# A change to a kernel

A Trainium2 kernel in raw Bass. Each change is traced through the code before it is run; then its result is given, and at the end why.

## The inputs

From the reference program:

~~~python
D_MODEL = 1024
BATCH = 1
SEQ = 512
DEPTH = 2
DA_HEADS = 4
DA_QK_DIM = 64
DA_V_DIM = 2 * DA_QK_DIM
DA_QK_WIDTH = DA_HEADS * 2 * DA_QK_DIM
DA_WIDTH = DA_HEADS * DA_V_DIM
ROPE_THETA = 500000.0
ROT_DIM = DA_QK_DIM // 4
Q_BLOCK = 128
HG_HEADS = 4
HG_K_DIM = 128
HG_V_DIM = 128
HG_K_WIDTH = HG_HEADS * HG_K_DIM
HG_V_WIDTH = HG_HEADS * HG_V_DIM
HG_CHUNK = 64
FFN_HIDDEN = -(-8 * D_MODEL // (3 * 256)) * 256
NORM_EPS = 1e-6
IN_SIZES = (DA_QK_WIDTH, DA_QK_WIDTH, DA_WIDTH,
            HG_K_WIDTH, HG_K_WIDTH, HG_K_WIDTH, HG_V_WIDTH, HG_V_WIDTH,
            D_MODEL, D_MODEL)
IN_WIDTH = sum(IN_SIZES)
D_MIX = D_MODEL
HEAD_DIM = 64
D_SC = D_MIX // 4
D_ATT = D_MIX // 2
D_CC = D_MIX // 4
N_Q_HEADS = D_ATT // HEAD_DIM
N_KV_HEADS = 2
GQA_GROUP = N_Q_HEADS // N_KV_HEADS
SC_WIDTH = 3
CC_WIDTH = 31
WINDOW = 128
BLOCK = 128
ROPE_THETA_2 = 10000.0
D_FF = 2816
LN_EPS = 1e-5
ALPHA = (2.0 * DEPTH) ** 0.25
BETA = (8.0 * DEPTH) ** -0.25
def setup_inputs(seed=0):
    out = dict(first_inputs(seed))
    for name, value in second_inputs(seed + 1).items():
        if name != "x":
            out[name + "_2"] = value
    return out
def setup_inputs(seed=0):
    import zlib
    import numpy as np
    out = dict(_drawn_inputs(seed))
    spreads = {}
    factors = {'da_norm': 4.342,
     'hg_norm': 6.102,
     'ffn_norm': 2.739,
     'attn_sink_2': 8.0,
     'cc_conv_b_2': 8.0,
     'cc_ln_g_2': 8.0,
     'cc_ln_b_2': 8.0}
    for name, (base, spread) in spreads.items():
        noise = np.random.default_rng([zlib.crc32(name.encode()), seed]).standard_normal(out[name].shape)
        drawn = base * np.exp(spread * noise) if base else spread * noise
        out[name] = __import__('jax').numpy.asarray(drawn.astype(out[name].dtype))
    for name, factor in factors.items():
        out[name] = (out[name] * factor).astype(out[name].dtype)
    return out
~~~

## The kernel

This version passes the check below. Parts that the changes do not touch are left out, as marked.

~~~python
import math
from contextlib import ExitStack
import numpy as np
import concourse.bass as bass
from concourse import mybir
FP = mybir.dt.float32
FR = mybir.dt.float32r
BF = mybir.dt.bfloat16
U8 = mybir.dt.uint8
I32 = mybir.dt.int32
ALU = mybir.AluOpType
# ... lines 12 to 18 stand in the diff
BIG = 1e30
PCOL = {}
# ... lines 21 to 34 left out
def flat(after):
    out, stack = [], list(after)
# ... lines 37 to 47 left out
class Queue:
    def __init__(self, sem, lat=60.0):
        self.sem = sem
# ... lines 51 to 54 left out
    def do(self, fn, *after, sig=True, cost=70.0):
# ... lines 56 to 62 left out
        self.ops.append((list(waits.items()), fn, self.sem if sig else None, 1))
        if sig:
            self.sem.n += 1
            self.sem.t[self.sem.n] = self.clock + self.lat
            return (self.sem, self.sem.n)
        return None
    def dma(self, out, in_, sem, *after):
        n = 1
        for d in out.shape:
            n *= d
        self.do(lambda e: e.dma_start(out, in_), *after, sig=False, cost=n * 4 / 350.0)
        w, fn, _, _ = self.ops[-1]
        self.ops[-1] = (w, fn, sem, 16)
        sem.n += 16
        sem.t[sem.n] = self.clock + 2000.0
        return (sem, sem.n)
    def last(self):
        return (self.sem, self.sem.n)
    def emit(self, e):
        for waits, fn, sem, inc in self.ops:
# ... lines 83 to 85 left out
            if sem is not None:
                ins.then_inc(sem.h, inc)
class Buf:
    def __init__(self, ap, free=None):
        self.ap = ap
        self.free = free if free is not None else []
class Ring:
    def __init__(self, bufs):
        self.all = list(bufs)
        self.q = list(bufs)
    def pop(self):
        b = min(self.q, key=lambda b: when(b.free))
        self.q.remove(b)
        return b
    def get(self):
# ... lines 101 to 106 stand in the diff
    def renew(self, toks):
        assert len(self.q) == len(self.all), "a buffer is still out"
        for b in self.q:
            b.free = list(toks)
# ... lines 111 to 114 left out
        self.tl = [None] * len(lo)
# ... lines 116 to 123 left out
def build_program(nc, a, stop=None):
    ctx = ExitStack()
    with ctx:
        P = Prog()
        nsem = [0]
        def sem():
            nsem[0] += 1
            return Sem(ctx.enter_context(nc.semaphore(f"s{nsem[0]}")))
        PE, AC, DV, PO = Queue(sem(), 200.0), Queue(sem()), Queue(sem()), Queue(sem())
        SP = Queue(sem())
        base = BASE
        names = [0]
        def at(off, cols, dt=FP, name=None):
            names[0] += 1
            t = nc.alloc_sbuf_tensor_at(f"{name or 'm'}_{names[0]}", [128, cols], dt, offset=base + off)
            return t
        KB = 1024
# ... lines 141 to 146 left out
        def here(cols, dt=FP, size=4, name=None):
            return at(take(cols * size), cols, dt, name)
        prm = here(NPRM, name="prm")
        cst = here(256, name="cst")
        ident, ones = cst[:, 0:128], cst[:, 128:256]
        onesr = here(128, FR, name="onesr")
# ... lines 153 to 165 stand in the diff
        D2_off = take(2048)
        D2 = at(D2_off, 512, FR, "D2")
        NR = 3
        raw = [here(1024, name="raw") for _ in range(NR)]
# ... lines 170 to 172 left out
        X = [at(X_off + 2 * KB * k, 512, name="X") for k in range(8)]
# ... lines 174 to 178 left out
        def big(kb, cols, dt=FP, size=4, name=None):
            o = int(kb * KB)
            assert o + cols * size <= BIGSZ, (name, kb, BIGSZ / KB)
            return at(B0 + o, cols, dt, name)
# ... lines 183 to 189 stand in the diff
                yield b.free
            return b
        def fence():
            return [PE.last(), AC.last(), DV.last(), PO.last()]
# ... lines 194 to 201 left out
        def act(out, in_, func, *after, bias=0.0, scale=1.0, accum=None):
            want = ACT_SET.get(func)
            n = cols_of(out)
            cost = 0.834 * n + (52 if in_psum(in_) else 93) + (93 if accum is not None else 0)
# ... lines 206 to 212 left out
            return AC.do(lambda e: e.activation(out, in_, func, bias=bias, scale=scale, accum_out=accum), *after,
                         cost=cost)
        def tt(out, x, y, op, *after, q=None):
            n = cols_of(out)
            return (q or DV).do(lambda e: e.tensor_tensor(out, x, y, op), *after,
                                cost=68 + n * (2.26 if q is PO else 1.042))
        def ts(out, x, s1, s2, o1, o2, *after, q=None):
            n = cols_of(out)
            cost = 68 + n * (1.18 if q is PO else 1.042 if in_psum(x) else 0.521)
            if s2 is None:
                return (q or DV).do(lambda e: e.tensor_scalar(out, x, s1, None, o1), *after, cost=cost)
            return (q or DV).do(lambda e: e.tensor_scalar(out, x, s1, s2, o1, o2), *after, cost=cost)
# ... lines 225 to 228 left out
        def copy(out, x, *after):
            return DV.do(lambda e: e.tensor_copy(out, x), *after,
                         cost=68 + cols_of(out) * (1.042 if in_psum(x) else 0.521))
# ... lines 232 to 236 left out
        def mm(out, l, r, start, stop, *after, sig=False):
            n = cols_of(out)
            if l.dtype == FP:
                cost = max(4 * 0.4167 * n + 4, 213)
            elif l.dtype == FR:
                cost = 0.4167 * n + 3 if n >= 256 else 216
            else:
                cost = 0.4167 * n + 3
            return PE.do(lambda e: e.matmul(out, l, r, start=start, stop=stop), *after, sig=sig, cost=cost)
        def tr(out, x, *after, sig=False):
            return PE.do(lambda e: e.transpose(out, x, ident), *after, sig=sig, cost=110)
        def mm3(out, Lh, Ll, Rh, Rl, start, stop, *after, sig=False):
            mm(out, Lh, Rh, start, False, *after)
            mm(out, Lh, Rl, False, False)
            return mm(out, Ll, Rh, False, stop, sig=sig)
        V4 = lambda t: t[:, :].rearrange("p (j c) -> p j c", j=4)
        class State:
            pass
# ... lines 255 to 266 stand in the diff
            w, n = chunks[c]
            s = c % NR
            raw_tok[c] = SP.dma(raw[s][:, 0:n], w, s_raw[s], raw_free[s])
        def prep(c):
            w, n = chunks[c]
            s = c % NR
            while c not in raw_tok:
                yield None
            yield [raw_tok[c], done.get(c - NR)]
# ... lines 276 to 287 stand in the diff
                ent[1] = next(ent[0])
            except StopIteration:
# ... lines 290 to 302 left out
        def spawn(g, lst=None):
            lst = side if lst is None else lst
            lst.append([g, None])
            return lst[-1]
# ... lines 307 to 318 left out
        def until(cond):
            while not cond():
                advance()
        def settle():
            until(lambda: not side and not first)
        NS.stuck = 0
        NS.evacs = 0
        NS.evaced = 0
        jobs = []
        def job(chs, nb, evac, before=None):
            ids = []
            for w, n, segs in chs:
                ids.append(len(chunks))
                chunks.append((w, n))
            jobs.append((ids, [c[2] for c in chs], nb, evac, before))
# ... lines 334 to 341 left out
        def run_jobs():
            for ids, segs, nb, evac, before in jobs:
# ... lines 344 to 346 left out
                for c, sg in zip(ids, segs):
# ... lines 348 to 350 left out
                    for i, (k, A, kt, b, st, sp) in enumerate(sg):
# ... lines 352 to 364 left out
                        mm(out, wh, A.hi[kt], st, False, hi_tok[c], A.th[kt], free)
                        mm(out, wh, A.lo[kt], False, False, A.tl[kt])
# ... lines 367 to 374 stand in the diff
        s_c, s_x, s_p, s_q = sem(), [sem() for _ in range(8)], sem(), sem()
        mst = big(20, 896, name="mst")
        posi = big(8, 512, I32, name="posi")
        lamv = big(10, 512, name="lamv")
        wst = big(18, 384, name="wst")
        t_c = SP.dma(prm[:, :], a["prm"], s_c)
        t_c = SP.dma(cst[:, :], a["cst"], s_c)
# ... lines 382 to 393 left out
        def col(name, i, n=1):
            return prm[:, PCOL[name] + i:PCOL[name] + i + n]
        def setup():
# ... lines 397 to 427 left out
            for l in range(2):
                li = 0.8 - 0.6 * math.exp(-0.3 * l)
                t0 = tt(nlam[:, l:l + 1], small[:, 2 * l + 1:2 * l + 2], small[:, 2 * l:2 * l + 1], ALU.subtract, t)
                t_l = ts(nlam[:, l:l + 1], nlam[:, l:l + 1], -li, None, ALU.add, None, t0)
                c0 = PCOL["da_norm"] + 4 * l
# ... lines 433 to 438 stand in the diff
            ang, n1, m1, m2 = [big(k, 512, name="rt") for k in (92, 94, 96, 98)]
            MAGIC = 12582912.0
            t = DV.do(lambda e: e.tensor_copy(ang[:, :], posi[:, :]), NS.t_q, fence())
            t = ts(ang[:, :], ang[:, :], col("invf", 0), None, ALU.mult, None, t, t_c)
# ... lines 443 to 451 left out
            K = 65536.0
# ... lines 453 to 520 left out
        TMP = Ring([Buf(big(84 + 2 * i, 512)) for i in range(4)])
# ... lines 522 to 538 left out
        FT = Ring([Buf(big(o, 512)) for o in (88, 90, 98, 100, 102, 104, 106)])
        H = Acts([t[:, :] for t in Hh], [t[:, :] for t in Hl])
        HP = Acts(H.hi, H.lo)
# ... lines 542 to 898 left out
        s_re = [sem() for _ in range(8)]
        s_sp = sem()
# ... lines 901 to 904 left out
        def in_job(l, n, evac, before=None):
            job([(a["win1"][l, n], 1024, [(k, H, k, 0, k == 0, k == 7) for k in range(8)])], 1, evac, before)
        def first_block(l):
# ... lines 908 to 970 left out
                def bef(h=h, st=st):
                    if h == 0:
                        start_layer()
                    st.free = fence()
# ... lines 975 to 1010 left out
                    def g():
                        if h == 0 and w == 0:
                            while hs[2].last_v is None:
                                yield None
                            for r_ in (QK_r, V_r, E4):
                                r_.renew([hs[2].last_v, hs[2].last_a])
                        if w == 2:
                            yield from da_v(st, b[0], t)
                        else:
                            yield from da_rope(st, w, b[0], t)
# ... lines 1021 to 1069 left out
            for n in range(8):
                def bef(n=n):
                    if n == 0:
                        until(lambda: len(NB.q) == 1)
                        for k in range(8):
                            xtok[k] = SP.dma(X[k][:, :], src[:, 512 * k:512 * k + 512], s_re[k], PE.last(),
                                             NS.oH_free())
                        ln_start()
                def ev(b, t, n=n):
                    xtok[n] = tt(X[n][:, :], X[n][:, :], b[0].ap[:, :], ALU.add, t, xtok[n])
                    banks.put(b[0], xtok[n])
                    prep_x(n, "ffn_norm", 8 * l + n, xtok[n], NS.hfree, NS.sfree)
# ... lines 1082 to 1089 stand in the diff
                s_ = {}
# ... lines 1091 to 1097 stand in the diff
                        x_ = yield from FT.get()
                        if useR:
                            t1 = tt(x_.ap[:, :], b[0].ap[:, :], R[:, :], ALU.mult, t, NS.tR, x_.free)
# ... lines 1101 to 1106 left out
                        s["g"] = x_
                    spawn(g())
                def ev_U(b, t, s=s_, n=n):
# ... lines 1110 to 1116 stand in the diff
                            yield None
                        x_ = s["g"]
                        if isfix:
                            t1 = tt(y_.ap[:, :], y_.ap[:, :], x_.ap[:, :], ALU.mult, t1, s["t"])
# ... lines 1121 to 1135 left out
                def bef(n=n):
                    if n == 0:
                        if before is not None:
                            before()
                        NS.hidfree = fence()
                        FT.renew(NS.hidfree)
                        hid.reset()
                up_job(gu(n, 0), 2 * n, fix, ev_G, bef)
                up_job(gu(n, 1), 2 * n + 1, fix, ev_U)
            for n in range(8):
# ... lines 1146 to 1150 left out
                def bef(n=n):
                    if n == 0:
                        until(lambda: len(FT.q) == len(FT.all))
                        ln_start()
                        NS.spill = []
                job(chs, 1, lambda b, t, n=n: acc(n, b[0], t), bef)
        def ffn_a(l):
# ... lines 1158 to 1165 left out
            ffn(lambda n, u: a["wgu1"][l, 2 * n + u], lambda n: a["wd1"][l, n], acc, True)
        L_m0, L_s1, L_s2, L_sq = [at(M_off + 2048 * i, 512) for i in range(4)]
        L_r = [at(M_off + 2048 * i, 512, FR)[:, :] for i in range(4)]
# ... lines 1169 to 1175 stand in the diff
            HP.reset()
            NS.sfree = fence()
            LN.m0 = LN.s1 = LN.s2 = None
            LN.n = 0
        def ln_acc(n, b, t, scale, name, l, final):
# ... lines 1181 to 1185 left out
            def g(t=t):
                if n == 0:
                    yield [t]
                    s_ = yield from bank()
# ... lines 1190 to 1192 left out
                    banks.put(s_, LN.m0)
                while LN.n != n:
                    yield None
                yield [LN.m0]
# ... lines 1197 to 1210 stand in the diff
                                   ALU.mult, ALU.subtract, th, NS.hfree)
# ... lines 1212 to 1218 stand in the diff
                spawn(ln_finish(name, l, 4.0 * EPS_LN if name != "ln2" else EPS_LN, final), first)
        def ln_finish(name, l, eps, final):
            while LN.n != 8:
# ... lines 1222 to 1248 left out
            tC = yield from spread(c_, rr, L_DC, bc, tc, f)
# ... lines 1250 to 1264 left out
        def true_h(k):
            while HP.nrd[k] < NFIX:
                yield None
            yield [HP.rd[k], xtok[k]]
            th = act(H.hi[k], X[k][:, :], ACT.Copy, xtok[k], HP.rd[k])
# ... lines 1270 to 1312 stand in the diff
            gu, dn = a[f"wgu{which + 1}"], a[f"wd{which + 1}"]
            nm = "ln1" if which == 1 else "ln3"
            begins = which == 1 and l == 0
# ... lines 1316 to 1321 stand in the diff
                    while not NS.R_ready or H.tl[7] is None:
                        yield None
                    for k in range(8):
                        xtok[k] = stt(X[k][:, :], X[k][:, :], col("final_norm", k), R[:, :], ALU.mult, ALU.mult,
                                      xtok[k], NS.tR, H.th[k], H.tl[k])
                        yield [xtok[k]]
# ... lines 1328 to 1330 left out
        MX = Acts([big(2 * i, 512, FR)[:, :] for i in range(8)], [big(16 + 2 * i, 512, FR)[:, :] for i in range(8)])
        q2 = [[big(32 + 4 * i + 2 * j, 512, FR) for j in range(2)] for i in range(4)]
        k2 = [big(o, 512, FR) for o in (48, 50, 103)]
        v2 = [big(52 + 2 * j, 512) for j in range(2)]
        e2 = Ring([Buf(big(56 + 1.5 * i, 384)) for i in range(4)])
        w2 = Ring([Buf(big(62 + 1.5 * i, 384)) for i in range(4)])
        p2 = Ring([Buf((big(68 + 3 * i, 384), big(69.5 + 3 * i, 384))) for i in range(2)])
        up = [big(74 + 2.25 * i, 542) for i in range(4)]
# ... lines 1339 to 1345 stand in the diff
        s_tb = sem()
        def mixer_b(l):
            M = State()
            def before():
# ... lines 1350 to 1357 left out
                for i in range(2):
                    M.tz = PO.do(lambda e, i=i: e.memset(v2[i][:, :], 0.0), f, cost=300)
                if l == 0:
                    SP.dma(C2[:, :], a["tab2"][:, 0:512], s_tb, f)
# ... lines 1362 to 1375 stand in the diff
                if j >= NFIX:
                    banks.put(b, t3)
# ... lines 1378 to 1383 left out
                TM2.put(z, tl)
                out[:] = tl
            def ev_k(b, t):
                M.k = []
# ... lines 1388 to 1394 stand in the diff
                    TM2.put(z, t2)
                    yield [t2]
                    hv = lambda x_, i: x_[:, :].rearrange("p (j h c) -> p j h c", j=4, h=2)[:, :, i, :]
                    t0 = act(hv(v2[0], 0), hv(s_.ap, 0), ACT.Copy, t2, M.tz)
                    t1 = act(hv(v2[1], 1), hv(s_.ap, 1), ACT.Copy, t2, M.tz)
                    M.v = [t0, t1]
                    banks.put(s_, t1)
                spawn(g())
            M.q = [[] for _ in range(4)]
            def unit(p, qt):
                k0, k1 = max(qt - 1, 0), min(qt + 2, 4)
                nk = 128 * (k1 - k0)
                sm = yield from st_ring.get()
# ... lines 1408 to 1414 stand in the diff
                    def window():
                        if qt > 0:
                            mm(b.ap[:, 0:128], identb[:, :], wmask[:, 0:128], False, False, NS.t_wm)
                        if qt < 3:
                            mm(b.ap[:, nk - 128:nk], identb[:, :], wmask[:, 128:256], False, False, NS.t_wm)
                    t = score(b.ap[:, 0:nk], q2[p], k2, c, qs, ks, window, M.q[p], M.k, b.free)
                    bs.append((b, t))
                M.nsc += 1
# ... lines 1423 to 1432 stand in the diff
                    te = act(e_.ap[:, 0:nk], b.ap[:, 0:nk], ACT.Exp, tn, e_.free, bias=ng[:, c:c + 1], scale=0.125,
# ... lines 1434 to 1439 stand in the diff
                t = DV.do(lambda e: e.reciprocal(r_, su), t, cost=81)
                ws = []
# ... lines 1442 to 1449 left out
                for c in range(2):
                    yield [ws[c][1]]
                    b = yield from bank()
                    for j in range(k1 - k0):
                        s_ = slice(128 * j, 128 * j + 128)
# ... lines 1455 to 1463 left out
                for c in range(2):
                    for j in range(k1 - k0):
                        t = mm(b.ap[:, 0:128], v2[c][:, 128 * (k0 + j):128 * (k0 + j) + 128],
                               pt.ap[c][:, 128 * j:128 * j + 128], n_ == 0, n_ == 2 * (k1 - k0) - 1, tp, M.v, b.free,
                               sig=(n_ == 2 * (k1 - k0) - 1))
# ... lines 1469 to 1473 left out
                tl = tt(MX.lo[2 + p][:, qs], b.ap[:, 0:128], MX.hi[2 + p][:, qs].bitcast(FP), ALU.subtract, th, M.f)
                banks.put(b, tl)
                M.att[p] += [th, tl]
# ... lines 1477 to 1489 stand in the diff
                            yield None
            M.v = None
            M.att = [[] for _ in range(4)]
            def ev_q(b, t, p):
                spawn(rope2(b[0], t, split_q, q2[p], M.q[p], 2 if p == 0 else NFIX))
                if p == 0:
                    MX.reset()
                    spawn(units())
# ... lines 1498 to 1504 stand in the diff
                        t1 = act(z.ap[:, :], b[0].ap[:, :], ACT.Sigmoid, t, z.free)
                        banks.put(b[0], t1)
                    M.sg[i] = (z, t1)
                spawn(g())
            def ev_a(b, t, i):
                def g():
                    while M.sg[i] is None:
# ... lines 1512 to 1518 stand in the diff
                        t1 = tt(up[i][:, 15:527], b[0].ap[:, :], z.ap[:, :], ALU.mult, t, tz, M.tz)
                        banks.put(b[0], t1)
                    TM2.put(z, t1)
                    yield from conv(i, t1)
                spawn(g())
# ... lines 1524 to 1530 stand in the diff
                def on_pool():
                    tp = act(cpo[i][:, :], up[i][:, 0:512], ACT.Copy, tu, M.f, scale=cw(0))
                    for k in range(1, NPO):
# ... lines 1534 to 1587 left out
                def g():
                    z = yield from CN.get()
                    t1 = act(z.ap[:, :], b[0].ap[:, :], ACT.Copy, t, z.free)
                    M.sc[i] = (z, t1)
                    banks.put(b[0], t1)
                spawn(g())
            def ev_h(b, t, i):
                def g():
                    while M.sc[i] is None:
                        yield None
                    z, tz = M.sc[i]
                    t1 = tt(up[2 + i][:, 1:513], b[0].ap[:, :], z.ap[:, :], ALU.mult, t, tz, M.tz)
                    banks.put(b[0], t1)
                    cw = lambda k: col("sc_w", 6 * l + 2 * k + i)
                    t2 = ts(z.ap[:, :], up[2 + i][:, 0:512], cw(0), None, ALU.mult, None, t1)
                    for k in (1, 2):
                        yield [t2]
                        t2 = stt(z.ap[:, :], up[2 + i][:, k:k + 512], cw(k), z.ap[:, :], ALU.mult, ALU.add, t2)
                    M.sd[i] = (z, t2)
# ... lines 1607 to 1627 left out
            for i in range(2):
                evs += [(2 + i, lambda b, t, i=i: ev_c(b, t, i)), (4 + i, lambda b, t, i=i: ev_h(b, t, i)),
# ... lines 1630 to 1644 stand in the diff
                  ("b1ln1", lambda: ffn_b(1, 1)), ("b1ln2", lambda: mixer_b(1)), ("b1ln3", lambda: ffn_b(1, 2))]
        for name, f in stages:
# ... lines 1647 to 1654 left out
        s_o = sem()
# ... lines 1656 to 1659 left out
        def _(e):
# ... lines 1661 to 1663 left out
        def _(e):
            AC.emit(e)
        @block.vector
        def _(e):
# ... lines 1668 to 1676 left out
BASE = (SCRATCH + 97 + 31) // 32 * 32
LIMIT = 229344
def host(inputs):
    f = lambda n: np.asarray(inputs[n])
    col = lambda v: np.ascontiguousarray(v.reshape(-1, 128).T)
    gb = lambda n: np.stack([f(n + "_g_2").reshape(16, 128), f(n + "_b_2").reshape(16, 128)], axis=1)
# ... lines 1683 to 1702 left out
    c8 = lambda w: np.ascontiguousarray(w.reshape(2, 8, 128, -1, 128).transpose(0, 3, 2, 1, 4)).reshape(2, -1, 128, 1024)
    c4 = lambda w: w.reshape(2, 4, 128, 8, 128).transpose(0, 3, 2, 1, 4)
    gu = lambda g, u: np.ascontiguousarray(np.stack([c8(g), c8(u)], axis=2)).reshape(2, 44, 128, 1024)
    dn = lambda w: np.ascontiguousarray(w.reshape(2, 22, 128, 8, 128).transpose(0, 3, 2, 1, 4)).reshape(2, 8, 128, 2816)
# ... lines 1707 to 1714 left out
    win2 = f("w_in_2")[:, :, cols_]
    wout2 = f("w_out_2")[:, rows_, :]
    inv2 = (10000.0 ** (-np.arange(32, dtype=np.float32) / np.float32(32))).astype(np.float32)
    ang = np.arange(512, dtype=np.float32)[None, :] * inv2[np.tile(hd, 2) % 32][:, None]
    sg2 = np.where(np.arange(128) % 32 < 16, -1.0, 1.0)[:, None]
# ... lines 1720 to 1728 stand in the diff
        "lam": np.ascontiguousarray(f("da_lambda").reshape(1, 512)),
        "cst": np.ascontiguousarray(cst), "msk": np.ascontiguousarray(msk),
        "win1": c8(f("w_in")),
# ... lines 1732 to 1740 stand in the diff
    import concourse.bacc as bacc
    from concourse.bass_utils import run_bass_kernel_spmd as run
# ... lines 1743 to 1751 left out
~~~

## The check

Each version is built for the chip and then run in the instruction-level simulator with its race detector on. The run must end, and the outputs must be finite and agree with the reference within bounds. A version can fail by a data race, a semaphore race, a deadlock, NaN or inf, wrong values, a read of memory that it has not written, or a refusal by the build. The simulator fills memory that was never written with NaN and refuses most reads of bytes that still belong to an earlier tile.

## Change 1, to the kernel above

~~~diff
--- before.py
+++ after.py
@@ -12,7 +12,14 @@
 ACT = mybir.ActivationFunctionType
 AX = mybir.AxisListType
 T = 512
+NFIX = 4
 DEPTH = 2
+HOLD = 2
+NPO = 20
+LN_DV = ((6, 7), (7,))
+LN_DV2 = ((1, 2, 3, 4, 5, 7), (7,))
+POOL_LO = (0, 1, 2, 3, 4)
+POOL_MX = range(0, 16, 2)
 EPS_RMS = 1e-6
 EPS_LN = 1e-5
 ALPHA = (2.0 * DEPTH) ** 0.25
@@ -101,6 +108,10 @@
         while not self.q:
             yield None
         return self.pop()
+    def get2(self):
+        while len(self.q) < 2:
+            yield None
+        return self.pop(), self.pop()
     def put(self, buf, *toks):
         buf.free = list(toks)
         self.q.append(buf)
@@ -153,13 +164,14 @@
         identb = here(128, BF, 2, name="identb")
         wmask = here(256, BF, 2, name="wmask")
         sink = here(16, name="sink")
+        nsink = here(16, name="nsink")
         M_off = take(8 * 1024)
         R = here(512, name="R")
         msk = here(7 * 128, U8, 1, name="msk")
         lbt = here(40, name="lbt")
         nlam = here(8, name="nlam")
         small = here(64, name="small")
-        fxt = here(16, name="fxt")
+        fxt = here(12 * NFIX, name="fxt")
         here4 = [(here(4, FR)[:, :], here(4, FR)[:, :]) for _ in range(2)]
         tabs = [here(512, name=f"tab{i}") for i in range(4)]
         C_t, S_t, RC, RS = tabs
@@ -183,7 +195,7 @@
         ps = [ctx.enter_context(nc.psum_tensor(f"ps{i}", [128, 512], FP)) for i in range(8)]
         banks = Ring([Buf(ps[i]) for i in range(8)])
         def bank():
-            while len(banks.q) < 3:
+            while len(banks.q) < NS.reserve:
                 yield None
             b = banks.pop()
             if when(b.free) > PE.clock:
@@ -255,12 +267,13 @@
         NS = State()
         NS.R_ready = False
         NS.ready = False
+        NS.reserve = 3
         chunks = []
         s_raw = [sem() for _ in range(NR)]
         raw_free = [[] for _ in range(NR)]
         raw_tok = {}
-        fixset = {}
         hi_tok, lo_tok, done = {}, {}, {}
+        on_pool = set()
         def load(c):
             if c >= len(chunks):
                 return
@@ -276,12 +289,9 @@
             hi_tok[c] = act(whi[s][:, 0:n], raw[s][:, 0:n], ACT.Copy, raw_tok[c], done.get(c - NR))
             yield [hi_tok[c]]
             lo_tok[c] = tt(wlo[s][:, 0:n], raw[s][:, 0:n], whi[s][:, 0:n].bitcast(FP), ALU.subtract,
-                           raw_tok[c], hi_tok[c], done.get(c - NR))
+                           raw_tok[c], hi_tok[c], done.get(c - NR), q=PO if c in on_pool else DV)
             raw_free[s] = [hi_tok[c], lo_tok[c]]
-            if c in fixset:
-                fixset[c]["split"] = True
-            else:
-                load(c + NR)
+            load(c + NR)
         first, side = [], []
         def run(lst, ent):
             try:
@@ -367,8 +377,6 @@
                         done[c] = mm(out, wl, A.hi[kt], False, sp, lo_tok[c], sig=True)
                         A.rd[kt] = done[c]
                         A.nrd[kt] += 1
-                        if c in fixset:
-                            fix_weights(c, k)
                 tok = done[ids[-1]]
                 spawn(evac_gen(evac, bks, tok, NS.evacs), first)
                 NS.evacs += 1
@@ -433,6 +441,7 @@
                 t_l = ts(prm[:, c0:c0 + 4], prm[:, c0:c0 + 4], 1.0 - li, None, ALU.mult, None, t_l, t_c)
             NS.t_lam = t_l
             NS.t_wm.append(act(wmask[:, :], wst[:, 0:256], ACT.Copy, NS.t_q))
+            NS.t_ns = ts(nsink[:, :], sink[:, :], -1.0, None, ALU.mult, None, NS.t_q)
             NS.t_msk = copy(msk[:, :], mst[:, :], NS.t_q)
             NS.ready = True
         def tables():
@@ -1082,8 +1091,8 @@
                 job([(a["wo"][l, n], 1024, [(k, mg, k, 0, k == 0, k == 7) for k in range(8)])], 1, ev, bef)
         def up_job(w, j, fix, ev, bef=None):
             A = HP if fix and j < NFIX else H
-            if A is HP:
-                fixset[len(chunks)] = {"j": j, "norm": fix, "split": False}
+            if fix and j in (POOL_MX if fix[0] == 'ln1' else POOL_LO):
+                on_pool.add(len(chunks))
             job([(w, 1024, [(k, A, k, 0, k == 0, k == 7) for k in range(8)])], 1, ev, bef)
         def ffn(gu, dn, acc, useR, before=None, fix=None):
             for n in range(22):
@@ -1091,7 +1100,7 @@
                 def ev_G(b, t, s=s_, n=n):
                     def g():
                         if fix and 2 * n < NFIX:
-                            x_, t1 = yield from fixed(2 * n, b[0], t, FT)
+                            x_, t1 = yield from fixed(fix, 2 * n, b[0], t, FT)
                             s["t"] = act(x_.ap[:, :], x_.ap[:, :], ACT.Silu, t1)
                             s["g"] = x_
                             return
@@ -1110,7 +1119,7 @@
                     def g():
                         isfix = fix and 2 * n + 1 < NFIX
                         if isfix:
-                            y_, t1 = yield from fixed(2 * n + 1, b[0], t, FT)
+                            y_, t1 = yield from fixed(fix, 2 * n + 1, b[0], t, FT)
                         else:
                             y_ = yield from FT.get()
                         while "g" not in s:
@@ -1169,7 +1178,6 @@
         L_DR, L_DC = [L_r[0], L_r[3]], [L_r[1], L_r[2]]
         L_C = RC
         LN = State()
-        NFIX = 4
         def ln_start():
             NS.hfree = PE.last()
             H.reset()
@@ -1197,14 +1205,15 @@
                 t = tt(X[n][:, :], X[n][:, :], L_m0[:, :], ALU.subtract, t, LN.m0)
                 xtok[n] = t
                 yield [t]
-                q = DV if n == 7 else PO
+                on_dv = LN_DV2 if name == "ln2" else LN_DV
+                q1, q2 = (DV if n in on_dv[i] else PO for i in range(2))
                 if not final:
                     th = act(H.hi[n], X[n][:, :], ACT.Copy, t, NS.hfree, scale=col(name, 16 * l + 2 * n))
                 if n == 0:
                     LN.s1 = PO.do(lambda e: e.tensor_copy(L_s1[:, :], X[0][:, :]), t, NS.sfree, cost=1830)
                     LN.s2 = act(L_s2[:, :], X[0][:, :], ACT.Square, t, NS.sfree)
                 else:
-                    LN.s1 = tt(L_s1[:, :], L_s1[:, :], X[n][:, :], ALU.add, t, LN.s1, q=q)
+                    LN.s1 = tt(L_s1[:, :], L_s1[:, :], X[n][:, :], ALU.add, t, LN.s1, q=q1)
                     t1 = act(L_sq[:, :], X[n][:, :], ACT.Square, t, LN.s2, NS.sfree)
                 if not final:
                     HP.tl[n] = stt(H.lo[n], X[n][:, :], col(name, 16 * l + 2 * n), H.hi[n].bitcast(FP),
@@ -1212,7 +1221,7 @@
                     HP.th[n] = th
                 if n:
                     yield [t1]
-                    LN.s2 = tt(L_s2[:, :], L_s2[:, :], L_sq[:, :], ALU.add, t1, LN.s2, q=q)
+                    LN.s2 = tt(L_s2[:, :], L_s2[:, :], L_sq[:, :], ALU.add, t1, LN.s2, q=q2)
                 LN.n += 1
             spawn(g(), first)
             if n == 7:
@@ -1270,43 +1279,54 @@
             yield [th]
             H.tl[k] = tt(H.lo[k], X[k][:, :], H.hi[k].bitcast(FP), ALU.subtract, th, HP.rd[k])
             H.th[k] = th
-        def fix_weights(c, k):
-            d = fixset[c]
-            s_, j = c % NR, d["j"]
-            name, l = d["norm"]
-            if k == 0:
-                until(lambda: len(banks.q) >= 1)
-                d["b"] = banks.pop()
-            b = d["b"]
-            t = mm(b.ap[:, 0:2], raw[s_][:, 128 * k:128 * k + 128], col(name, 16 * l + 2 * k, 2), k == 0, k == 7,
-                   raw_tok[c], b.free, t_c, sig=(k == 7))
-            if k < 7:
-                return
-            def g():
-                yield [t]
-                LN.tfx[j] = act(fxt[:, 2 * j:2 * j + 2], b.ap[:, 0:2], ACT.Copy, t, LN.fxfree[j])
-                banks.put(b, LN.tfx[j])
-                while not d["split"]:
-                    yield None
-                raw_free[s_] = raw_free[s_] + [t]
-                load(c + NR)
-            LN.tfx[j] = None
-            spawn(g(), first)
-        LN.tfx = [None] * 8
-        LN.fxfree = [None] * 8
-        def fixed(j, b, t, ring):
-            z = yield from ring.get()
-            u = yield from ring.get()
-            while LN.tfx[j] is None:
+        FX = Ring([Buf(big(96, 512)), Buf(big(108, 512)), Buf(at(D2_off, 512))])
+        FXG = [big(92, 512), big(94, 512)]
+        NORMS = [("ln1", 0), ("ln2", 0), ("ln3", 0), ("ln1", 1), ("ln2", 1)]
+        s_fx = [sem() for _ in range(4)]
+        fx_tok = {}
+        fx_read = [[] for _ in range(3)]
+        def weight_sums(norm):
+            i = NORMS.index(norm)
+            base = 4 * NFIX * (i % 3)
+            f = [FX.f]
+            for hf in range(2):
+                for p in range(2):
+                    tg = SP.dma(FXG[p][:, :], a["gb"][i, 1024 * p + 512 * hf:1024 * p + 512 * hf + 512]
+                                .unsqueeze(0).broadcast_to([128, 512]), s_fx[3], f)
+                for j in range(NFIX):
+                    z = yield from FX.get()
+                    k = FX.all.index(z)
+                    t = SP.dma(z.ap[:, :], a["wfix"][i, j, :, 512 * hf:512 * hf + 512], s_fx[k], z.free)
+                    yield [t, tg]
+                    b = yield from bank()
+                    t1 = None
+                    for p in range(2):
+                        o = fxt[:, base + 4 * j + 2 * hf + p:base + 4 * j + 2 * hf + p + 1]
+                        t1 = DV.do(lambda e, z=z, b=b, p=p, o=o: e.scalar_tensor_tensor(
+                            out=b.ap[:, :], in0=z.ap[:, :], scalar=1.0, in1=FXG[p][:, :], op0=ALU.mult, op1=ALU.mult,
+                            accum_out=o), t, tg, t1, b.free, fx_read[i % 3], cost=662)
+                    banks.put(b, t1)
+                    FX.put(z, t1)
+                f = [t1]
+            FX.f = f
+            yield [t1]
+            v = fxt[:, base:base + 4 * NFIX].rearrange("p (j h c) -> p j h c", h=2, c=2)
+            fx_tok[norm] = tt(v[:, :, 0, :], v[:, :, 0, :], v[:, :, 1, :], ALU.add, t1)
+        def fixed(norm, j, b, t, ring, two=None):
+            i = NORMS.index(norm)
+            c = 4 * NFIX * (i % 3) + 4 * j
+            while H.tl[7] is None:
                 yield None
+            z, u = two if two else (yield from ring.get2())
             t1 = tt(z.ap[:, :], b.ap[:, :], R[:, :], ALU.mult, t, NS.tR, z.free)
             banks.put(b, t1)
-            t2 = act(u.ap[:, :], L_C[:, :], ACT.Identity, LN.tC, LN.tfx[j], u.free,
-                     scale=fxt[:, 2 * j:2 * j + 1], bias=fxt[:, 2 * j + 1:2 * j + 2])
+            t2 = act(u.ap[:, :], L_C[:, :], ACT.Identity, LN.tC, fx_tok[norm], u.free,
+                     scale=fxt[:, c:c + 1], bias=fxt[:, c + 1:c + 2])
             yield [t2]
-            LN.fxfree[j] = [t2]
+            fx_read[i % 3] = fx_read[i % 3][-NFIX + 1:] + [t2]
             t1 = tt(z.ap[:, :], z.ap[:, :], u.ap[:, :], ALU.add, t1, t2)
-            ring.put(u, t1)
+            if not two:
+                ring.put(u, t1)
             yield [t1]
             return z, t1
         def ffn_b(l, which):
@@ -1316,6 +1336,15 @@
             def acc(n, b, t):
                 ln_acc(n, b, t, 2.0 * ALPHA, nm, l, stop == f"b{l}{nm}" or (which == 2 and l == 1))
             def before():
+                def sums():
+                    while not NS.R_ready or H.tl[7] is None:
+                        yield None
+                    FX.f = fence()
+                    FX.renew(FX.f)
+                    for norm in ((("ln1", l), ("ln2", l)) if which == 1 else (("ln3", l),)):
+                        if norm in NORMS:
+                            yield from weight_sums(norm)
+                spawn(sums())
                 if not begins:
                     return
                 def g():
@@ -1339,7 +1368,7 @@
         cacc = [big(83 + 2 * i, 512) for i in range(2)]
         cpo = [big(87 + 2 * i, 512) for i in range(2)]
         cpr = Ring([Buf(big(91 + 2 * i, 512)) for i in range(2)])
-        TM2 = Ring([Buf(big(95 + 2 * i, 512)) for i in range(4)])
+        TM2 = Ring([Buf(big(o, 512)) for o in (95, 97, 99, 101, 105, 107)])
         c_sq, c_D, c_mu = L_s1, [L_r[0], L_r[3]], L_s2
         CN = Ring([Buf(RS)])
         C2, S2 = C_t, S_t
@@ -1362,14 +1391,13 @@
                     NS.ttab = SP.dma(S2[:, :], a["tab2"][:, 512:1024], s_tb, f)
             def rope2(b, tok, f, dst, out, j=NFIX):
                 if j < NFIX:
-                    z, t = yield from fixed(j, b, tok, TM2)
                     while H.tl[7] is None:
                         yield None
-                    w = yield from TM2.get()
+                z, w = yield from TM2.get2()
+                if j < NFIX:
+                    _, t = yield from fixed(("ln1", l), j, b, tok, TM2, (z, w))
                     x_ = z.ap
                 else:
-                    z = yield from TM2.get()
-                    w = yield from TM2.get()
                     x_, t = b.ap, tok
                 t2 = swap(w.ap[:, :], x_[:, :], 16, t, w.free)
                 t3 = tt(z.ap[:, :], x_[:, :], C2[:, :], ALU.mult, t, t2, NS.ttab, z.free)
@@ -1388,7 +1416,7 @@
                 spawn(rope2(b[0], t, split_k, k2, M.k, 0))
             def ev_v(b, t):
                 def g():
-                    z, t1 = yield from fixed(1, b[0], t, TM2)
+                    z, t1 = yield from fixed(("ln1", l), 1, b[0], t, TM2)
                     s_ = yield from bank()
                     for j in range(4):
                         t2 = tr(s_.ap[:, 128 * j:128 * j + 128], z.ap[:, 128 * j:128 * j + 128], t1, s_.free, sig=(j == 3))
@@ -1408,7 +1436,7 @@
                 mx, ng, su, r_ = (sm.ap[:, 2 * i:2 * i + 2] for i in range(4))
                 qs = slice(128 * qt, 128 * qt + 128)
                 ks = slice(128 * k0, 128 * k1)
-                sk = sink[:, 8 * l:8 * l + 8].rearrange("p (c i) -> p c i", c=2)[:, :, p]
+                sk, nsk = (x_[:, 8 * l:8 * l + 8].rearrange("p (c i) -> p c i", c=2)[:, :, p] for x_ in (sink, nsink))
                 bs, es = [], []
                 for c in range(2):
                     b = yield from bank()
@@ -1423,10 +1451,9 @@
                 for c, (b, t) in enumerate(bs):
                     yield [t]
                     tm = reduce_max(mx[:, c:c + 1], b.ap[:, 0:nk], t, sm.free)
-                t = ts(mx, mx, 0.125, None, ALU.mult, None, tm)
-                t = tt(mx, mx, sk, ALU.max, t, NS.t_q)
-                tn = ts(ng, mx, -1.0, None, ALU.mult, None, t)
-                tx = tt(mx, sk, mx, ALU.subtract, tn)
+                tn = DV.do(lambda e: e.scalar_tensor_tensor(out=ng, in0=mx, scalar=-0.125, in1=nsk, op0=ALU.mult,
+                                                            op1=ALU.min), tm, NS.t_ns)
+                tx = tt(mx, sk, ng, ALU.add, tn, NS.t_q)
                 yield [tn]
                 for c, (b, t) in enumerate(bs):
                     e_ = yield from e2.get()
@@ -1434,6 +1461,7 @@
                              accum=su[:, c:c + 1])
                     banks.put(b, te)
                     es.append(e_)
+                M.holds -= 1
                 te = act(mx, mx, ACT.Exp, tx)
                 yield [te]
                 t = tt(su, su, mx, ALU.add, te)
@@ -1477,13 +1505,16 @@
                 if len(M.att[p]) == 8:
                     MX.th[2 + p] = MX.tl[2 + p] = M.att[p]
             def units():
-                M.nsc = 0
+                M.nsc = M.holds = 0
                 n = 0
                 for p in range(4):
                     while not M.q[p] or M.v is None or not M.k:
                         yield None
                     yield M.q[p] + M.k
                     for qt in range(4):
+                        while M.holds >= HOLD:
+                            yield None
+                        M.holds += 1
                         spawn(unit(p, qt))
                         n += 1
                         while M.nsc < n:
@@ -1498,7 +1529,7 @@
             def ev_sig(b, t, i):
                 def g():
                     if 3 + 2 * i < NFIX:
-                        z, t1 = yield from fixed(3 + 2 * i, b[0], t, TM2)
+                        z, t1 = yield from fixed(("ln1", l), 3 + 2 * i, b[0], t, TM2)
                         t1 = act(z.ap[:, :], z.ap[:, :], ACT.Sigmoid, t1)
                     else:
                         z = yield from TM2.get()
@@ -1512,7 +1543,7 @@
                         yield None
                     z, tz = M.sg[i]
                     if 4 + 2 * i < NFIX:
-                        y, t1 = yield from fixed(4 + 2 * i, b[0], t, TM2)
+                        y, t1 = yield from fixed(("ln1", l), 4 + 2 * i, b[0], t, TM2)
                         t1 = tt(up[i][:, 15:527], y.ap[:, :], z.ap[:, :], ALU.mult, t1, tz, M.tz)
                         TM2.put(y, t1)
                     else:
@@ -1524,7 +1555,6 @@
             M.sg = [None] * 2
             M.cv = [None] * 2
             M.cp = [None] * 2
-            NPO = 22
             def conv(i, tu):
                 cw = lambda k: col("cc_w", 62 * l + 2 * k + i)
                 ta = ts(cacc[i][:, :], up[i][:, NPO:NPO + 512], cw(NPO), col("cc_b", 2 * l + i), ALU.mult, ALU.add, tu, M.f)
@@ -1630,15 +1660,20 @@
                         (i, lambda b, t, i=i: ev_b(b, t, i))]
             for n, (tile, ev) in enumerate(evs):
                 up_job(a["win2"][l, tile], n, ("ln1", l), ev, before if n == 0 else None)
-            order = [0, 1, 6, 7, 2, 3, 4, 5]
-            for n in range(8):
-                def bef(n=n):
-                    if n == 0:
-                        until(lambda: len(TM2.q) == len(TM2.all) and MX.tl[6] is not None and MX.tl[7] is not None)
-                        ln_start()
+            order = [0, 1, 2, 3, 6, 7, 4, 5]
+            def bef4():
+                NS.reserve = 2
+            def ev4(b, t):
+                NS.reserve = 3
+                ln_start()
+                for n in range(4):
+                    ln_acc(n, b[n], t, ALPHA, "ln2", l, stop == f"b{l}ln2")
+            job([(a["wout2"][l, c], 1024, [(4 * i + n, MX, order[2 * c + i], n, c == i == 0, c == 3 and i == 1)
+                                           for i in range(2) for n in range(4)]) for c in range(4)], 4, ev4, bef4)
+            for n in range(4, 8):
                 def ev(b, t, n=n):
                     ln_acc(n, b[0], t, ALPHA, "ln2", l, stop == f"b{l}ln2")
-                job([(a["wout2"][l, n], 1024, [(k, MX, k, 0, k == order[0], k == order[-1]) for k in order])], 1, ev, bef)
+                job([(a["wout2"][l, n], 1024, [(k, MX, k, 0, k == order[0], k == order[-1]) for k in order])], 1, ev)
         stages = [("mix0", lambda: first_block(0)), ("ffn0", lambda: ffn_a(0)), ("mix1", lambda: first_block(1)),
                   ("ffn1", lambda: ffn_a(1)),
                   ("b0ln1", lambda: ffn_b(0, 1)), ("b0ln2", lambda: mixer_b(0)), ("b0ln3", lambda: ffn_b(0, 2)),
@@ -1720,9 +1755,24 @@
     tab2 = np.concatenate([np.cos(ang.astype(np.float64)), sg2 * np.sin(ang.astype(np.float64))], axis=1).astype(np.float32)
     wm = np.concatenate([np.where(t < j, -1e30, 0.0), np.where(t > j, -1e30, 0.0), np.zeros((128, 128))],
                         axis=1).astype(np.float32)
+    wo2 = np.array(c8(wout2))
+    w8 = wout2.reshape(2, 8, 128, 8, 128)
+    for c in range(4):
+        for i in range(2):
+            for n in range(4):
+                wo2[:, c, :, 128 * (4 * i + n):128 * (4 * i + n + 1)] = w8[:, [0, 1, 2, 3, 6, 7, 4, 5][2 * c + i], :, n, :]
     gu2 = lambda w: gu(w[:, :, :2816], w[:, :, 2816:])
+    wgu1, wgu2, wi2 = gu2(f("ffn1_w_gu_2")), gu2(f("ffn2_w_gu_2")), c8(win2)
+    first = [10, 11, 6, 14, 12, 15, 13][:NFIX]
+    nat = lambda w: w.reshape(128, 8, 128).transpose(2, 1, 0).reshape(128, 1024)
+    wfix = [[wi2[0, t] for t in first], [wgu2[0, j] for j in range(NFIX)], [wgu1[1, j] for j in range(NFIX)],
+            [wi2[1, t] for t in first], [wgu2[1, j] for j in range(NFIX)]]
+    wfix = np.stack([np.stack([nat(w) for w in ws]) for ws in wfix])
+    gbr = np.stack([np.concatenate([f(n + "_g_2")[l], f(n + "_b_2")[l]]) for n, l in
+                    (("ln1", 0), ("ln2", 0), ("ln3", 0), ("ln1", 1), ("ln2", 1))])
     x = f("x")[0]
     arr = {
+        "wfix": np.ascontiguousarray(wfix), "gb": np.ascontiguousarray(gbr),
         "xT": np.ascontiguousarray(x.T.reshape(8, 128, 512).transpose(1, 0, 2)).reshape(128, 4096),
         "pos": np.ascontiguousarray(f("positions")).astype(np.int32, copy=False),
         "prm": np.ascontiguousarray(prm),
@@ -1732,9 +1782,9 @@
         "wab": np.ascontiguousarray(np.concatenate([c4(f("w_a")), c4(f("w_b"))], axis=3)).reshape(2, 8, 128, 1024),
         "wo": c8(f("w_o")), "wgu1": gu(f("w_gate"), f("w_up")), "wd1": dn(f("w_down")),
         "sink": np.ascontiguousarray(f("attn_sink_2").reshape(1, 16)), "wmask": wm, "tab2": tab2,
-        "wgu2": gu2(f("ffn1_w_gu_2")), "wd2": dn(f("ffn1_w_down_2")),
-        "wgu3": gu2(f("ffn2_w_gu_2")), "wd3": dn(f("ffn2_w_down_2")),
-        "win2": c8(win2), "wout2": c8(wout2),
+        "wgu2": wgu1, "wd2": dn(f("ffn1_w_down_2")),
+        "wgu3": wgu2, "wd3": dn(f("ffn2_w_down_2")),
+        "win2": wi2, "wout2": wo2,
     }
     return arr
 def kernel(**inputs):
~~~

### Trace

1. Hunks in order.
- Constants: `NFIX`, `HOLD`, `NPO = 20`, engine-choice tuples.
- `Ring.get2`: pops two buffers at once.
- `nsink` (64 B) added; `fxt` grows from 16 to 48 columns.
- `bank()` threshold becomes `NS.reserve` (3, or 2 during the new job).
- `prep`: `wlo` subtraction on GpSimd for `on_pool` chunks; `fixset` gating and `fix_weights` removed.
- `setup`: `nsink = -sink`, token `NS.t_ns`.
- `up_job`, `ev_G`, `ev_U`: `on_pool` filled, `fixed` takes the norm.
- `ln_acc`: `q1`, `q2` per chain.
- `weight_sums`: `FX` (96 KB, 108 KB, `D2_off`), `FXG` (92, 94 KB), `s_fx[0..3]`, one PSUM bank per tile; new `fixed`.
- `ffn_b.before`: spawns `sums`.
- `TM2` gains 105 and 107 KB; `rope2` uses `get2`.
- `unit`: fused max, `M.holds`.
- `wout2`: one four-bank job, `ln_start` moved into `ev4`.
- Host: `wo2`, `wfix`, `gb`.

2. Semaphores. Can a wait on `s_fx[3]` be met by the wrong increments? Per half, two DMAs raise it; `tg` keeps the second token, so waits are at 32, 64, 96, and so on. The Trainium skill, DMA: Bandwidth & Descriptors, warns that an intermediate count on a shared semaphore proves nothing; only full counts are used here. The next pair waits `f = [t1]`, a VectorE op that waited `tg`. `s_fx[k]` belongs to one buffer, and its next DMA waits `z.free`, which is `t1` or a fence containing `DV.last()`. One DMA per buffer is in flight at a time.

3. `weight_sums` ordering. Both `scalar_tensor_tensor` ops write `b.ap[:, :]`; the second waits the first through `t1`, the first waits `b.free`. `z`, `b`, `p`, `o` are bound as lambda defaults. Inputs are SBUF from partition 0, output fp32 PSUM, legal for VectorE. The bank's next matmul group opens with `start`. The final in-place add waits the last `t1` on the `DV` count. How `accum_out` reduces on this instruction: the Trainium skill does not say; the code uses it as a row sum.

4. Indices. For i=0, j=1: columns 4 (hf0, g), 5 (hf0, b), 6, 7 (hf1). The view `(j h c)` adds 6,7 into 4,5; `fixed` has c=4, scale column 4, bias column 5, as the old pair (g sum, b sum). For i=4, j=3: base 16, columns 28..31; the highest is 32+15=47 of 48. All 16 columns per base are written before the add. `gb[i]` is g then b; offsets `1024*p + 512*hf` end at 2048. `nat` turns [p, k, m] into [m, 128k+p], matching the feature order of g.

5. Producer before consumer. `ffn_b(0,1)` makes (ln1,0) and (ln2,0), used by `mixer_b(0)` and `ffn_b(0,2)`. `ffn_b(0,2)` makes (ln3,0) for `ffn_b(1,1)`, which makes (ln1,1) and (ln2,1). (ln3,1) is filtered out. Slots 0 and 1 are rewritten while slot 2 is read; the rewrite waits `fx_read[i % 3]`, holding the last four `t2`. `wfix` rows pair ln2 with ffn2 of the same layer and (ln3,0) with `wgu1[1]`. Tiles [10, 11, 6, 14] fit j=0 k, 1 v, 2 first q, 3 first gate; the `evs` list itself is left out.

6. Aliasing. During an FFN, `FT` sits at 88, 90, 98..108 KB; `FXG` and `FX` fill 92..98 and 108..110, disjoint from it. In the mixer these bytes are `cpr` and `TM2`. Entering: `FX.f = fence()` is taken after `H.tl[7]` is set, and `renew` hands it to all three buffers, `D2` included once `NS.R_ready` holds. Leaving: at most 16 tiles are issued across a 52-job FFN, and every DMA is consumed by a VectorE op, so the mixer's fence `f` covers them; the renewals there are left out. `TM2` 105..109 clears `k2` at 103..105. `BIGSZ` is left out, so the assert for 110 KB cannot be summed.

7. `fixed` and `rope2`. With `two`, u is `w`: `t2` writes it after `u.free`, the add reads it, and `swap` overwrites it after `t`, that add. `t3` rewrites `z` after `t2`. The four fixed jobs hold four banks until `H.tl[7]`, which needs `HP.nrd[7] >= 4`, met once those jobs are issued; four banks remain against a reserve of 3. `TM2`: k, v, q take 6 buffers, the gate tile waits on `get2` until returns arrive, none of which depends on it.

8. Removed gating. `raw[s]` is no longer read by TensorE, so `raw_free = [hi_tok, lo_tok]` lists all readers. On GpSimd the subtraction touches SBUF only and keeps its three waits; `done.get(c - NR)` orders it after the matmuls reading `wlo[s]`. Whether GpSimd may write a float32r tile, the Trainium skill does not say.

9. LN chains. `LN.s1` and `LN.s2` pass tokens whichever engine runs them; `L_sq` is rewritten after `LN.s2`. Engine changes stay ordered.

10. Softmax. min(-0.125·mx, -sk) equals -max(0.125·mx, sk), the old `ng`; `tx = sk + ng` equals the old `sk - mx`. The write to `mx` waits `tn`, its reader. `ng` is written after `tm`, which waited `sm.free`. `nsink` is written in `setup` after `NS.t_q` and read after `NS.t_ns`.

11. Four-bank job. c=0: segments (0..3, MX0, start), (4..7, MX1). c=2: MX6, MX7. c=3, i=1: MX5 with stop. Each group has its own bank. The host places `w8[:, order[2c+i], :, n, :]` at column block 4i+n with the same order; chunks 4..7 keep the `c8` layout used by jobs 4..7.

12. Moved `ln_start`. `ev4` runs after matmuls that consumed MX6 and MX7, so the conv norm's use of `L_s1`, `L_s2`, `L_r` is already issued and inside `NS.sfree = fence()`. `NS.hfree` covers all readers of `H`. Evacuations carry `NS.evacs` order numbers, and `ev4` is spawned before those of jobs 4..7.

13. Bank starvation. The job holds 4 banks while units still run. Unit A takes two (4 to 2), unit B one (2 to 1), then B needs 2 free. A returns its banks once it gets `e2` buffers; those return through `w2`, whose release needs a bank. A cycle requires older units filling all of `e2` and `w2` at once; `st_ring`'s size and lines 1442 to 1449 and 1455 to 1463 are left out, so no cycle is shown.

14. Weighing. No printed line yields a fault. Open points, in order: bank starvation in step 13, the 110 KB assert, the GpSimd write of `wlo`, the accumulator meaning. The riskiest new access is the DMA into `FXG` and `FX` over mixer bytes, closed by `FX.f = fence()` with `FX.renew(FX.f)`. The forecast is a pass.

Verdict before the run: it passes the check (chance of passing: 70 in 100).

### Result

The version passed the check.

## Why change 1 passed

A near version failed with a data race:

~~~text
RaceCondition: Single-core race (core 0)
WRITE(ps2) without proper synchronization with prior op WRITE(ps2) which is DVE instruction #1649, but this WRITE is only synchronized with DVE instructions through #1646.
Prior Instruction I-9938 : DVE TensorScalarPtr wait:S[s29]>=16 out=[dt.float32@ps2_set:[[512, 128], [1, 512]], dt.float32@fxt_12_60_set:[[48, 128], [1, 1]]] in=[dt.float32@m_211_259_set:[[512, 128], [1, 512]], 1, dt.float32@m_214_262_set:[[512, 128], [1, 512]]] op0=AluOpType.mult reverse0=False op1=AluOpType.mult reverse1=False apply_transpose=False is_tensor_scalar_addr=False is_scalar_tensor_tensor=True is_tensor_tensor_scan=False negate_second_output=False  update:S[s3]++1
[cut]
~~~

From that version to this one (the hunks that bear on the fault; 26 others are left out):

~~~diff
--- before.py
+++ after.py
@@ -1283,9 +1300,10 @@
                     yield [t, tg]
                     b = yield from bank()
+                    t1 = None
                     for p in range(2):
                         o = fxt[:, base + 4 * j + 2 * hf + p:base + 4 * j + 2 * hf + p + 1]
                         t1 = DV.do(lambda e, z=z, b=b, p=p, o=o: e.scalar_tensor_tensor(
                             out=b.ap[:, :], in0=z.ap[:, :], scalar=1.0, in1=FXG[p][:, :], op0=ALU.mult, op1=ALU.mult,
-                            accum_out=o), t, tg, b.free, fx_read[i % 3], cost=662)
+                            accum_out=o), t, tg, t1, b.free, fx_read[i % 3], cost=662)
                     banks.put(b, t1)
                     FX.put(z, t1)
~~~

The weakest point is the p loop in `weight_sums`. Both `scalar_tensor_tensor` ops write the whole of `b.ap[:, :]` as a throwaway output; of their outputs only `accum_out=o` differs. The passing version orders them with `t1 = None` before the loop and `t1` in the wait list `t, tg, t1, b.free, fx_read[i % 3]`. At p=0, `t1` is None; at p=1, it is the token of the p=0 op.

The near version waits only on `t, tg, b.free, fx_read[i % 3]`, so nothing names the p=0 op. Its message shows a WRITE(ps2) against the prior DVE instruction #1649, synchronized only through #1646. The prior instruction, I-9938, has a `[128, 512]` output in `ps2` and a second output into `fxt`, which matches this op. The message is cut before the later writer; it is likely the p=1 op.

The rule comes from the message: two VectorE writes to the same PSUM bytes need a wait or an explicit drain between them, even though one queue issues both. It does not reach TensorE matmuls of one row tile: `mm3` writes one `out` three times with no wait between, and the kernel passes. The Trainium skill, VectorE: DVE Perf Modes, measures stale reads between consecutive DVE ops without a semaphore, not write after write. The product left in the bank is never read, so harm on a chip is doubtful (not run).

The trace in hindsight. No step here misjudges the code's order. Step 6 is loose in one place: `TM2` ends at 109 KB, so the last 1 KB of the `FX` buffer at 108 KB lies in neither `cpr` nor `TM2`. Step 3 decided it: "the second waits the first through `t1`" is the wait the near version lacks. The column counts of step 4 (4 to 7, 28 to 31, 47 of 48), the waits at 32, 64, 96, and the 16 tiles across 52 jobs recount correctly.

Steps 5, 6, 12 and 13 rested on left-out lines: `evs`, `BIGSZ`, the mixer's renewals, the evacuation order, `st_ring`. Step 3 guessed that `accum_out` is a row sum.

For the build and simulator, the result settles the 110 KB assert, bank starvation, the GpSimd write of `wlo` and the row sum. Step 14 ranked the `FXG`/`FX` DMA riskiest; the failure shown lies in the double write instead.

To carry over. When consecutive VectorE ops in raw Bass share a throwaway main output and differ in `accum_out`, check that the later op waits on the earlier op's token. The race detector counts the unread output as a write and does not accept VectorE's queue order.
